# A change to a kernel

A Trainium2 kernel in raw Bass. Each change is traced through the code before it is run; then its result is given, and at the end why.

## The inputs

From the reference program:

~~~python
D_MODEL = 1024
BATCH = 1
SEQ = 1024
DEPTH = 1
D_MIX = D_MODEL
D_ATTN = D_MIX // 2
D_POOL = D_MIX - D_ATTN
HEAD_DIM = 64
N_Q_HEADS = D_ATTN // HEAD_DIM
N_KV_HEADS = 2
Q_PER_KV = N_Q_HEADS // N_KV_HEADS
D_KV = N_KV_HEADS * HEAD_DIM
WINDOW = 128
BLOCK = 128
N_BUCKETS = 32
MAX_DISTANCE = 128
POOL_WINDOWS = (2, 4, 8, 16)
N_POOL_GROUPS = len(POOL_WINDOWS)
POOL_GROUP = D_POOL // N_POOL_GROUPS
D_IN = 2 * D_ATTN + 2 * D_KV + 2 * D_POOL
EPS = 1e-6
NEG = -1e30
CHUNK = 64
N_PREV_CHUNKS = 8
BAND_CHUNKS = N_PREV_CHUNKS + 1
N_HEADS = 16
D_ATTN_2 = N_HEADS * HEAD_DIM
D_CONV = D_MODEL
CONV_WIDTH = 3
MAX_REL = 256
D_FF = 4 * D_MODEL
N_BRANCHES = 2
NEG_INF = -1e30
_drawn_inputs = setup_inputs
def setup_inputs(seed=0):
    out = dict(first_inputs(seed))
    for name, value in second_inputs(seed + 1).items():
        if name != "x":
            out[name + "_2"] = value
    return out
def setup_inputs(seed=0):
    import zlib
    import numpy as np
    out = dict(_drawn_inputs(seed))
    spreads = {}
    factors = {'attn_sink': 8.0,
     'q_norm_g_2': 8.0,
     'k_norm_g_2': 8.0,
     'rel_bias_2': 3.345,
     'conv_b_2': 7.381,
     'b_gate_2': 8.0}
    for name, (base, spread) in spreads.items():
        noise = np.random.default_rng([zlib.crc32(name.encode()), seed]).standard_normal(out[name].shape)
        drawn = base * np.exp(spread * noise) if base else spread * noise
        out[name] = __import__('jax').numpy.asarray(drawn.astype(out[name].dtype))
    for name, factor in factors.items():
        out[name] = (out[name] * factor).astype(out[name].dtype)
    return out
~~~

## The kernel

This version passes the check below. Parts that the changes do not touch are left out, as marked.

~~~python
import concourse.bass as bass
from concourse import mybir
from contextlib import ExitStack
import numpy as np
P = 128
T = 1024
NT = T // P
D = 1024
KB = D // P
CW = 256
HD = 64
EPS = 1e-6
# ... lines 13 to 19 left out
    def __init__(self, eng, sem, base=0):
        self.eng, self.sem, self.base, self.n = eng, sem, base, 0
# ... lines 22 to 27 left out
class Tally:
    def __init__(self, sem):
        self.sem, self.base = sem, 0
    def at(self, n):
        return self.sem, self.base + n
def program(nc, io, out):
    ctx = ExitStack()
    with ctx:
        def sb(stack, name, shape, dt=F32):
            return stack.enter_context(nc.sbuf_tensor(name, shape, dt))
        def sem(name):
            return ctx.enter_context(nc.semaphore(name))
# ... lines 40 to 42 left out
        gup1 = dram("gup1_fm", (1536, T))
# ... lines 44 to 50 left out
        a_hi = sb(ctx, "a_hi", [P, KB, T], F32R)
        a_lo = sb(ctx, "a_lo", [P, KB, T], F32R)
# ... lines 53 to 55 left out
        res = sb(ctx, "res", [P, 8, T])
# ... lines 57 to 59 left out
        ps = ctx.enter_context(nc.psum_tensor("ps", [P, 8, 512], F32))
# ... lines 61 to 83 left out
        def load_weights(sp, first, last):
            for s0, s1, w, row0, col0 in segs:
                lo, hi = max(s0, first), min(s1, last)
# ... lines 87 to 120 left out
            def _(sp):
                load_weights(sp, start + 2, min(start + count + 2, N_CHUNKS))
            @block.gpsimd
            def _(pool):
                split_weights(pool, start + 1, min(start + count + 1, N_CHUNKS), start, used)
# ... lines 126 to 152 left out
        def phase_fm(start, count, dst, conv=None):
# ... lines 154 to 157 left out
            with ExitStack() as mem, nc.Block() as block:
# ... lines 159 to 172 left out
                def _(pe):
                    pe_fm(pe, start, count, u0)
# ... lines 175 to 206 left out
                if conv is not None:
                    @block.vector
                    def _(dve):
                        dve.sem_inc(c_st[0], 16)
                        dve.sem_inc(c_st[1], 16)
                        link = Chain(dve, c_self)
                        link(nc.vector.memset(cu[:, 0:2], 0.0))
                        dve.wait_ge(c_par, 32)
                        with dve.Fori(0, count // 2) as i:
                            link = Chain(dve, c_self, i * 16 + 1)
# ... lines 217 to 229 left out
        def phase_fm_gated(start, row0, add):
# ... lines 231 to 233 left out
            with ExitStack() as mem, nc.Block() as block:
# ... lines 235 to 237 left out
                g_in = [sem(f"gate_in{row0}_{s}") for s in range(2)]
                b_in, gated = sem(f"gate_b_in{row0}"), sem(f"gated{row0}")
# ... lines 240 to 242 left out
                def _(pe):
                    pe_fm(pe, start, count, u0)
                @block.scalar
                def _(act):
                    act.dma_start(gb[:, :], io["b_gate_2"]).then_inc(b_in, 16)
                    act.wait_ge(b_in, 16)
                    with act.Fori(0, count) as i:
                        for s in range(2):
                            act.wait_ge(ev_fm, i * 2 + (u0 + s + 3))
                            act.dma_start(gt[:, s, :], gate2[bass.ds(i * (2 * P) + (row0 + s * P), P), :]).then_inc(g_in[s], 16)
                        for s in range(2):
                            act.wait_ge(g_in[s], (i + 1) * 16)
                            nc.scalar.activation(gt[:, s, :], gt[:, s, :], ACT.Sigmoid,
                                                 bias=gb[:, bass.ds(i * 2 + (row0 // P + s), 1)]).then_inc(gated, 1)
                @block.vector
                def _(dve):
                    with dve.Fori(0, count // 2) as i:
                        for q in range(4):
                            u = i * 4 + (u0 + q)
                            dve.wait_ge(gated, i * 4 + (q + 1))
                            dve.wait_ge(mm_fm, u + 1)
                            dst = res[:, bass.ds(i * 4 + q, 1), :].rearrange("p a n -> p (a n)")
                            if not add:
                                nc.vector.tensor_tensor(dst, both_banks(q), gt[:, q % 2, :], ALU.mult).then_inc(ev_fm, 1)
                            else:
                                nc.vector.tensor_tensor(tmp[:, :], both_banks(q), gt[:, q % 2, :], ALU.mult).then_inc(ev_fm, 1)
                                dve.wait_ge(ev_fm, u + 5)
                                nc.vector.tensor_tensor(dst, dst, tmp[:, :], ALU.add).then_inc(self_, 1)
                                dve.wait_ge(self_, i * 4 + (q + 1))
# ... lines 272 to 297 left out
        def phase_tm(start, sections, dst, finish=None):
# ... lines 299 to 305 left out
            with ExitStack() as mem, nc.Block() as block:
# ... lines 307 to 324 left out
                def _(pe):
                    each_chunk(pe, lambda j, q, before, col, normed:
                               tm_chunk(pe, j + start, (start + q) % 2, j + c0, a_hi, a_lo))
                @block.vector
                def _(dve):
                    def chunk(j, q, before, col, normed):
                        dve.wait_ge(st_tm[q], (before + (v0[q] + 1)) * 16)
                        for t in range(NT):
                            dve.wait_ge(mm_tm, j * 8 + (c0 * 8 + t + 1))
                            nc.vector.tensor_copy(stage[:, q, t, :], ps[:, t, 0:CW]).then_inc(ev_tm, 1)
                        if normed:
                            rows = stage[:, q, :, :].rearrange("p t (h d) -> p (t h) d", d=HD)
                            link = Chain(dve, h_self, j * 6)
                            dve.wait_ge(ev_tm, j * 8 + (c0 * 8 + 16))
                            link(nc.vector.tensor_tensor(square[:, :, :], rows, rows, ALU.mult))
                            nc.vector.tensor_reduce(hst[:, 0, :], square[:, :, :], axis=AX.X, op=ALU.add).then_inc(h_sq, 1)
# ... lines 341 to 346 left out
                            nc.vector.tensor_tensor(hst[:, 5, :], hst[:, 4, :], hst[:, 2, :], ALU.mult).then_inc(h_done, 1)
                            dve.wait_ge(h_done, j * 2 + 1)
                            nc.vector.tensor_tensor(rows, rows, hst[:, 5, :].unsqueeze(2).to_broadcast([P, NT * heads, HD]),
                                                    ALU.mult).then_inc(h_done, 1)
# ... lines 351 to 353 left out
                def _(act):
                    def chunk(j, q, before, col, normed):
                        if normed:
                            act.wait_ge(h_sq, j + 1)
                            nc.scalar.activation(hst[:, 1, :], hst[:, 0, :], ACT.Sqrt, scale=1.0 / HD,
                                                 bias=eps_t[:, :]).then_inc(h_root, 1)
                            act.wait_ge(h_done, j * 2 + 2)
                        else:
                            act.wait_ge(ev_tm, j * 8 + (c0 * 8 + 16))
                        act.dma_start(dst_v[:, :, bass.ds(col, CW)], stage[:, q, :, :]).then_inc(st_tm[q], 16)
                    each_chunk(act, chunk)
                    for q in range(2):
                        act.wait_ge(st_tm[q], 16 * (tm_stores[q] + 1))
                    if finish is not None:
                        act.wait_ge(*finish)
# ... lines 369 to 372 left out
        with ExitStack() as mem, nc.Block() as block:
# ... lines 374 to 381 left out
            def _(sp):
                load_weights(sp, 0, 2)
            @block.gpsimd
            def _(pool):
                nc.gpsimd.memset(zero[:, :], 0.0).then_inc(made, 1)
                nc.gpsimd.memset(eps_t[:, :], EPS).then_inc(made, 1)
                nc.gpsimd.memset(ident[:, :], 0.0).then_inc(made, 1)
                pool.wait_ge(made, 3)
                nc.gpsimd.affine_select(out=ident[:, :], in_=ident[:, :], compare_op=ALU.not_equal, fill=1.0,
                                        base=0, pattern=[[-1, P]], channel_multiplier=1).then_inc(made, 1)
                split_weights(pool, 0, 1, 0, None)
                pool.wait_ge(made, 4)
            @block.scalar
            def _(act):
                act.dma_start(tab2[:, :], io["rel_rev_2"]).then_inc(tab_in, 16)
                act.dma_start(tab1[:, :], io["rel_bias"]).then_inc(tab_in, 16)
                act.dma_start(onehot[:, :], io["onehot"]).then_inc(tab_in, 16)
                act.sem_inc(ev_fm, 4)
                act.sem_inc(st_fm[0], 16)
                act.sem_inc(st_fm[1], 16)
            @block.tensor
            def _(pe):
                pe.wait_ge(tab_in, 48)
                nc.tensor.matmul(ps[0:8, 0, 0:257], tab1[:, :], onehot[:, :], start=True, stop=True).then_inc(e_mm, 1)
            @block.vector
            def _(dve):
                dve.sem_inc(ev_tm, 8)
                dve.sem_inc(st_tm[0], 16)
                dve.sem_inc(st_tm[1], 16)
                nc.vector.memset(e1[:, :], NEG).then_inc(e_done, 1)
                nc.vector.memset(e2[:, :], 0.0).then_inc(e_done, 1)
                dve.wait_ge(tab_in, 48)
                dve.wait_ge(e_done, 2)
                nc.vector.tensor_copy(e2[:, 0:383], tab2[:, 0:1].to_broadcast([16, 383])).then_inc(e_done, 1)
                nc.vector.tensor_copy(e2[:, 383:767], tab2[:, 0:384]).then_inc(e_done, 1)
                dve.wait_ge(e_mm, 1)
                nc.vector.tensor_copy(e1[:, 127:384], ps[0:8, 0, 0:257]).then_inc(e_done, 2)
# ... lines 419 to 421 left out
        row_in = [Tally(sem(f"row_in{s}")) for s in range(4)]
        n_dve, n_normed, n_turned = (Tally(sem(n)) for n in ("n_dve", "n_normed", "n_turned"))
        n_hi, n_lo = Tally(sem("n_hi")), Tally(sem("n_lo"))
        def phase_norm(name, x_src, gain, out_start=None, post_gain=None, x_dst=None, next_start=None, next_dst=None, next_col=0,
# ... lines 426 to 434 left out
            with ExitStack() as mem, nc.Block() as block:
# ... lines 436 to 448 left out
                def _(sp):
                    for t in range(NT):
                        if t >= 4:
                            sp.wait_ge(*row_in[t % 4].at(16))
                        sp.dma_start(res[:, t, :], x_src[t * P:(t + 1) * P, :]).then_inc(row_in[t % 4].sem, 16)
                        if t == 0:
                            sp.dma_start(g_pre[:, :], gain.partition_broadcast(P)).then_inc(n_gain_in.sem, 16)
                            if post:
                                sp.dma_start(g_post[:, :], post_gain.partition_broadcast(P)).then_inc(n_gain_in.sem, 16)
                    if meanwhile is not None:
                        meanwhile(sp)
                    if count:
                        load_weights(sp, start + 2, start + count + 2)
                if count:
                    @block.gpsimd
                    def _(pool):
                        split_weights(pool, start + 1, start + count + 1, start, used, rolled=False)
# ... lines 466 to 469 left out
                def _(act):
                    n_self = [0]
                    def stats(src, t, j):
# ... lines 473 to 475 left out
                        act.wait_ge(*n_sq.at(n_self[0]))
                        nc.scalar.activation(st[:, 1:2], st[:, 0:1], ACT.Sqrt, scale=1.0 / D,
                                             bias=eps_t[:, :]).then_inc(n_root.sem, 1)
                    def x_stats(t):
                        if leads:
                            act.wait_ge(*n_added.at(t + 1))
                        else:
                            act.wait_ge(*row_in[t % 4].at(16 * (t // 4 + 1)))
                        if x_dst is not None:
                            act.dma_start(x_dst[t * P:(t + 1) * P, :], res[:, t, :]).then_inc(n_stored.sem, 16)
                        stats(res[:, t, :], t, norms - 1)
                    for s in range(first, steps + 1):
# ... lines 488 to 493 left out
                        if 0 <= t < NT:
                            act.wait_ge(*n_turned.at(t + 1))
                            nc.scalar.activation(a_hi[:, :, t * P:(t + 1) * P], both(t), ACT.Copy).then_inc(n_hi.sem, 1)
                        t = s - 9
                        if follows and 0 <= t < NT:
                            act.wait_ge(*n_pair.at(2 * t + 2))
                            nc.scalar.activation(stage[:, t, :], ps[:, 4 + t % 4, :], ACT.Copy).then_inc(n_pair_out.sem, 1)
                            act.wait_ge(*n_pair_out.at(t + 1))
                            act.dma_start(next_dst[t * P:(t + 1) * P, next_col:next_col + 2 * CW], stage[:, t, :]).then_inc(n_stored.sem, 16)
                    stores = (NT if x_dst is not None else 0) + (NT if follows else 0)
                    if stores:
                        act.wait_ge(*n_stored.at(16 * stores))
                @block.vector
                def _(dve):
                    link = Chain(dve, n_dve.sem, n_dve.base)
                    def rstd(t, j):
# ... lines 510 to 513 left out
                        dve.wait_ge(*n_root.at(order))
# ... lines 515 to 530 left out
                    if leads:
                        for c in range(3):
                            for t in range(NT):
                                if c == 0 and not post:
                                    dve.wait_ge(*row_in[t % 4].at(16 * (t // 4 + 1)))
                                unit_out(c, t)
                    dve.wait_ge(*n_gain_in.at(32 if post else 16))
                    for s in range(first, steps):
# ... lines 539 to 544 left out
                        if post and 0 <= t < NT:
# ... lines 546 to 548 left out
                            dve.wait_ge(*row_in[t % 4].at(16 * (t // 4 + 1)))
                            nc.vector.tensor_tensor(res[:, t, :], res[:, t, :], mt[:, t, :], ALU.add).then_inc(n_added.sem, 1)
                        t = s - 2
                        if 0 <= t < NT:
                            r = rstd(t, norms - 1)
                            if leads:
                                dve.wait_ge(*n_added.at(t + 1))
                            else:
                                dve.wait_ge(*row_in[t % 4].at(16 * (t // 4 + 1)))
                            nc.vector.scalar_tensor_tensor(mt[:, t, :], res[:, t, :], r, g_pre[:, :],
                                                           ALU.mult, ALU.mult).then_inc(n_normed.sem, 1)
                        t = s - lag - 1
                        if 0 <= t < NT:
                            dve.wait_ge(*n_hi.at(t + 1))
                            nc.vector.tensor_tensor(a_lo[:, :, t * P:(t + 1) * P], both(t),
                                                    a_hi[:, :, t * P:(t + 1) * P].bitcast(F32), ALU.subtract).then_inc(n_lo.sem, 1)
                    chained[0] = link.n
                @block.tensor
                def _(pe):
# ... lines 568 to 571 left out
                    for s in range(first, steps):
                        if leads and s < NT:
                            before = 2 * 8 + 4 + s if s < 4 else 3 * 8 + s - 4
                            pe.wait_ge(ev_tm, 8 + c0 * 8 + before + 1)
                            tm_unit(s, 4 + s % 4, 0, (out_start + 3) % 2, a_hi, a_lo, range(KB)).then_inc(mm_tm, 1)
                        t = s - 8
                        if follows and 0 <= t < NT:
                            if t == 0:
                                pe.wait_ge(split_done, next_start + 2)
                            pe.wait_ge(*n_lo.at(t + 1))
                            if t >= 4:
                                pe.wait_ge(*n_pair_out.at(t - 3))
                            elif leads:
                                pe.wait_ge(ev_tm, 8 + c0 * 8 + 3 * 8 + 4 + t + 1)
                            for q in range(2):
                                tm_unit(t, 4 + t % 4, q * CW, (next_start + q) % 2, a_hi, a_lo, range(KB)).then_inc(n_pair.sem, 1)
                        t = s - lag
                        if 0 <= t < NT:
                            pe.wait_ge(*n_normed.at(t + 1))
                            if t >= 2:
                                pe.wait_ge(*n_lo.at(t - 1))
# ... lines 593 to 602 left out
        def phase_attention(name, pairs, src, q_col, k_col, v_col, grouped, back, fwd, ext, norm_gains, sinks,
# ... lines 604 to 610 left out
            with ExitStack() as mem, nc.Block() as block:
# ... lines 612 to 634 left out
                scored, shifted, exped, scaled = S("scored"), S("shifted"), S("exped"), S("scaled")
                turned, hi_p, lo_p = S("turned"), S("hi_p"), S("lo_p")
# ... lines 637 to 671 left out
                def _(pe):
# ... lines 673 to 683 left out
                    def turn(i, m):
                        k0, k1 = window(m % 8)
                        pe.wait_ge(scaled, i * STEPS + (m + 1))
# ... lines 687 to 750 left out
                def _(act):
# ... lines 752 to 764 left out
                    def round_hi(head, slot, r):
                        act.wait_ge(turned_r, head * 2 + (r + 1))
                        cols = slice(r * 512, (r + 1) * 512)
                        nc.scalar.activation(q_st[0:HD, slot, cols], ps[0:HD, T_BANK, :], ACT.Copy,
                                             scale=gains[0:HD, 0:1])
# ... lines 770 to 773 left out
                    def v_high(head, slot):
                        act.wait_ge(head_in, (head + 1) * 48)
                        nc.scalar.activation(v_st[:, slot, :, 0:HD], v_raw[:, :, :], ACT.Copy).then_inc(hi_v, 1)
# ... lines 777 to 789 left out
                    def body(i, first, last, gemm, gemm_before):
                        for n in range(STEPS + 2 if last else STEPS):
# ... lines 792 to 804 left out
                            if evacuate and n % 2 == 0:
# ... lines 806 to 808 left out
                                nc.scalar.activation(stage[:, x % 2, :], ps[:, G_BANK + x % 2, :], ACT.Copy).then_inc(ev_h, 1)
# ... lines 810 to 814 left out
                            if n <= STEPS and not (first and n < 1):
# ... lines 816 to 818 left out
                                for sl, cnt, bank, cols in pt_groups(m):
                                    ins = nc.scalar.activation(pt_hi[:, sl:sl + cnt, cols],
                                                               ps[:, bank, 0:cnt * P].rearrange("p (j n) -> p j n", n=P),
                                                               ACT.Copy)
                                ins.then_inc(hi_p, 1)
                            if n % 2 and not (first and n < 2):
# ... lines 825 to 827 left out
                                nc.scalar.activation(o_tmp[:, :], ps[HD:P, O_BANK, 0:256], ACT.Copy).then_inc(o_half, 1)
# ... lines 829 to 844 left out
                def _(dve):
# ... lines 846 to 855 left out
                    if normed:
                        nc.vector.tensor_scalar(gains[0:HD, :], gains[0:HD, :], 0.125, None, ALU.mult).then_inc(const_ok, 1)
# ... lines 858 to 861 left out
                    def round_lo(head, slot, r):
                        dve.wait_ge(hi_r, head * 2 + (r + 1))
                        cols = slice(r * 512, (r + 1) * 512)
                        nc.vector.scalar_tensor_tensor(q_st[HD:P, slot, cols], ps[0:HD, T_BANK, :], gains[0:HD, 0:1],
                                                       q_st[0:HD, slot, cols].bitcast(F32), ALU.mult, ALU.subtract)
                        for side in range(2):
                            ins = nc.vector.scalar_tensor_tensor(k_lo[side * HD:(side + 1) * HD, slot, cols],
                                                                 ps[HD:P, T_BANK, :], gains[HD:P, 0:1],
                                                                 k_hi[HD:P, slot, cols].bitcast(F32),
                                                                 ALU.mult, ALU.subtract)
                        ins.then_inc(lo_r, 1)
                    def v_low(head, slot):
                        dve.wait_ge(hi_v, head + 1)
                        nc.vector.tensor_tensor(v_st[:, slot, :, HD:P], v_raw[:, :, :],
                                                v_st[:, slot, :, 0:HD].bitcast(F32), ALU.subtract)
# ... lines 877 to 879 left out
                    PER = STEPS * (4 if sinks is not None else 2)
                    def body(i, first, last, gemm, gemm_before):
                        link = Chain(dve, dve_self, i * PER)
                        for n in range(STEPS + 2 if last else STEPS):
                            hh, nn = n // 8, n % 8
                            if n < STEPS:
# ... lines 886 to 892 left out
                                if not (first and n < 2):
                                    dve.wait_ge(turned, i * STEPS + (n - 1))
                                dve.wait_ge(scored, i * STEPS + (n + 1))
                                nc.vector.memset(st[:, s, 6:7], 0.0)
                                link(nc.vector.tensor_tensor_reduce(out=tile_view(prob, s, 0, nk), in0=score_view(nk),
                                                                    in1=tile_view(bias, hh, off, nk), scale=1.0,
                                                                    scalar=-3.0e38, op0=ALU.add, op1=ALU.max,
                                                                    accum_out=st[:, s, 0:1]))
                                if sinks is not None:
                                    link(nc.vector.tensor_tensor(st[:, s, 0:1], st[:, s, 0:1],
                                                                 sink_t[:, bass.ds(i * 2 + hh, 1)], ALU.max))
                                nc.vector.tensor_scalar(st[:, s, 1:2], st[:, s, 0:1], -1.0, None, ALU.mult).then_inc(shifted, 1)
                                total = st[:, s, 2:3]
                                if normed:
                                    dve.wait_ge(exped, i * STEPS + (n + 1))
                                else:
                                    dve.wait_ge(exped, i * (2 * STEPS) + (2 * n + 2))
                                    total = st[:, s, 5:6]
                                    link(nc.vector.tensor_tensor(total, st[:, s, 2:3], st[:, s, 4:5], ALU.add))
                                link(nc.vector.reciprocal(st[:, s, 3:4], total))
                                nc.vector.tensor_scalar(prob[:, s, 0:w], prob[:, s, 0:w], st[:, s, 3:4], None,
                                                        ALU.mult).then_inc(scaled, 1)
                            if n <= STEPS and not (first and n < 1):
                                m = n - 1
                                dve.wait_ge(hi_p, i * STEPS + (m + 1))
                                for sl, cnt, bank, cols in pt_groups(m):
                                    ins = nc.vector.tensor_tensor(pt_lo[:, sl:sl + cnt, cols],
                                                                  ps[:, bank, 0:cnt * P].rearrange("p (j n) -> p j n", n=P),
                                                                  pt_hi[:, sl:sl + cnt, cols].bitcast(F32), ALU.subtract)
                                ins.then_inc(lo_p, 1)
                            if n % 2 and not (first and n < 2):
                                m = n - 2
                                h, g = m % STEPS // 8, (m % 8) // 2
                                dve.wait_ge(o_half, i * 8 + (m // 2 + 1))
                                pair = i + (m // STEPS)
                                out_rows = res[h * HD:(h + 1) * HD, bass.ds(pair, 1), g * 256:(g + 1) * 256]
                                nc.vector.tensor_tensor(out_rows.rearrange("p a n -> p (a n)"), ps[0:HD, O_BANK, 0:256],
                                                        o_tmp[:, :], ALU.add).then_inc(o_done, 1)
                            if n < STEPS and not (last and n >= 8):
                                head, slot = i * 2 + (hh + 1), (hh + 1) % 2
                                if nn == 5:
                                    v_low(head, slot)
                                if nn in (3, 6):
                                    round_lo(head, slot, nn // 4)
                        if not last:
                            link.close(PER)
# ... lines 939 to 979 stand in the diff
                    for g in range(4):
# ... lines 981 to 1058 stand in the diff
                    tile = sb(mem, f"split_in_{name}", [P, 2, T])
                    @block.sync
                    def _(sp):
                        for j in range(KB):
                            if j >= 2:
                                sp.wait_ge(*n_lo.at(j - 1))
                            sp.dma_start(tile[:, j % 2, :], src[j * P:(j + 1) * P, :]).then_inc(row_in[j % 2].sem, 16)
                def row(j):
                    return res[:, j, :] if src is None else tile[:, j % 2, :]
                @block.scalar
                def _(act):
                    for j in range(KB):
                        if src is not None:
                            act.wait_ge(*row_in[j % 2].at(16 * (j // 2 + 1)))
                        nc.scalar.activation(a_hi[:, j, :], row(j), ACT.Copy).then_inc(n_hi.sem, 1)
                @block.vector
                def _(dve):
                    for j in range(KB):
                        dve.wait_ge(*n_hi.at(j + 1))
                        nc.vector.tensor_tensor(a_lo[:, j, :], row(j), a_hi[:, j, :].bitcast(F32),
                                                ALU.subtract).then_inc(n_lo.sem, 1)
            n_hi.base += KB
            n_lo.base += KB
            for s in range(2):
                row_in[s].base += 16 * KB // 2 if src is not None else 0
        def phase_mlp():
            start = W_MLP[0][0]
            u0, c0 = fm_units[0], tm_chunks[0]
            with ExitStack() as mem, nc.Block() as block:
                u_hi = sb(mem, "u_hi", [P, KB, T], F32R)
                u_lo = sb(mem, "u_lo", [P, KB, T], F32R)
                tmp = sb(mem, "mlp_tmp", [P, T])
                relued, squared, u_h, u_l = sem("relued"), sem("squared"), sem("u_h"), sem("u_l")
                o_st = sem("o_st")
                @block.sync
                def _(sp):
                    load_weights(sp, start + 2, N_CHUNKS)
                    for t in range(NT):
                        sp.wait_ge(ev_tm, 8 + c0 * 8 + 15 * 8 + t + 1)
                        sp.dma_start(out[0, t * P:(t + 1) * P, :], res[:, t, :]).then_inc(o_st, 16)
                    sp.wait_ge(o_st, 16 * NT)
                @block.gpsimd
                def _(pool):
                    def one(i, n, last=False):
                        slot = (start + n) % 2
                        pool.wait_ge(raw_in, i * 128 + (start + n + 1) * 16)
                        j = n - 2
# ... lines 1106 to 1111 left out
                        nc.gpsimd.tensor_tensor(w_hi[slot][:, :, :], w_raw[:, :, :],
                                                zero[:, 0:1].unsqueeze(2).to_broadcast([P, KB, CW]),
                                                ALU.add).then_inc(hi_done, 1)
                        pool.wait_ge(hi_done, i * 8 + (start + n + 1))
                        nc.gpsimd.tensor_tensor(w_lo[slot][:, :, :], w_raw[:, :, :], w_hi[slot][:, :, :].bitcast(F32),
                                                ALU.subtract).then_inc(split_done, 1)
# ... lines 1118 to 1123 left out
                def _(pe):
                    with pe.Fori(0, 4) as i:
                        n0, ug, cg = i * 8 + start, i * 8 + u0, i * 4 + c0
                        pe.wait_ge(ev_tm, i * 32 + (c0 * 8 + 8))
                        for q in range(8):
                            fm_unit(pe, i * 8 + (start + q // 2), (start + q // 2) % 2, q % 2, i * 8 + (u0 + q), q % 4)
                        for c in range(4):
                            late = None
                            if c == 0:
                                pe.wait_ge(u_l, i * 8 + 7)
                                late = lambda: pe.wait_ge(u_l, i * 8 + 8)
                            tm_chunk(pe, i * 8 + (start + 4 + c), (start + 4 + c) % 2, i * 4 + (c0 + c), u_hi, u_lo, late)
                @block.scalar
                def _(act):
                    with act.Fori(0, 4) as i:
                        for q in range(8):
                            act.wait_ge(mm_fm, i * 8 + (u0 + q + 1))
                            if q:
                                act.wait_ge(u_l, i * 8 + q)
                            nc.scalar.activation(tmp[:, :], both_banks(q % 4), ACT.Relu).then_inc(ev_fm, 1)
                            act.wait_ge(squared, i * 8 + (q + 1))
                            nc.scalar.activation(u_hi[:, q, :], tmp[:, :], ACT.Copy).then_inc(u_h, 1)
                @block.vector
                def _(dve):
                    with dve.Fori(0, 4) as i:
                        for q in range(8):
                            dve.wait_ge(ev_fm, i * 8 + (u0 + q + 5))
                            nc.vector.tensor_tensor(tmp[:, :], tmp[:, :], tmp[:, :], ALU.mult).then_inc(squared, 1)
                            dve.wait_ge(u_h, i * 8 + (q + 1))
                            nc.vector.tensor_tensor(u_lo[:, q, :], tmp[:, :], u_hi[:, q, :].bitcast(F32),
                                                    ALU.subtract).then_inc(u_l, 1)
                        for c in range(4):
                            for t in range(NT):
                                dve.wait_ge(mm_tm, i * 32 + (c0 * 8 + c * 8 + t + 1))
                                dst = res[:, t, c * CW:(c + 1) * CW]
                                nc.vector.tensor_tensor(dst, ps[:, t, 0:CW], dst, ALU.add).then_inc(ev_tm, 1)
        x_in = io["x"][0]
        def store_diagonals(sp):
            sp.dma_start(ext1, e1[:, :].unsqueeze(1).to_broadcast([8, P, 768])).then_inc(e_st, 16)
            sp.dma_start(ext2, e2[:, :].unsqueeze(1).to_broadcast([16, P, 768])).then_inc(e_st, 16)
# ... lines 1164 to 1166 left out
        phase_attention("a1", 4, qkv1, 0, 512, 640, True, 1, 1, ext1, None, io["attn_sink"], W_GUP1, 3, gup1)
# ... lines 1168 to 1181 left out
def t5_onehot():
    picks = np.zeros((32, 257), np.float32)
    for r in range(-128, 129):
# ... lines 1185 to 1187 left out
        else:
            bucket = 8
            while bucket < 15 and n ** 8 >= 8 ** 8 * 16 ** (bucket - 7):
# ... lines 1191 to 1193 left out
def pool_counts():
    inv = np.zeros((4, 16), np.float32)
    for g, w in enumerate((2, 4, 8, 16)):
        left, right = w // 2, w - 1 - w // 2
        for n, t in enumerate(list(range(8)) + list(range(T - 8, T))):
            inv[g, n] = 1.0 / (min(t + right + 1, T) - max(t - left, 0))
# ... lines 1200 to 1227 left out
~~~

## The check

Each version is built for the chip and then run in the instruction-level simulator with its race detector on. The run must end, and the outputs must be finite and agree with the reference within bounds. A version can fail by a data race, a semaphore race, a deadlock, NaN or inf, wrong values, a read of memory that it has not written, or a refusal by the build. The simulator fills memory that was never written with NaN and refuses most reads of bytes that still belong to an earlier tile.

## Change 1, to the kernel above

~~~diff
--- before.py
+++ after.py
@@ -939,41 +939,51 @@
                     pair_loop(dve, body)
         def phase_mix1():
             windows = (2, 4, 8, 16)
+            slots = 6
             with ExitStack() as mem, nc.Block() as block:
-                gin = sb(mem, "mix_gate", [P, 2, T])
-                uin = sb(mem, "mix_u", [P, 2, T])
-                pad = sb(mem, "mix_pad", [P, 2, T + 16])
+                gate = sb(mem, "mix_gate", [P, slots, T])
+                u = sb(mem, "mix_u", [P, 4, T + 16])
+                sums = sb(mem, "mix_sums", [P, 2, T + 16])
+                y = sb(mem, "mix_y", [P, T])
                 y_hi = sb(mem, "mix_y_hi", [P, T], F32R)
                 y_lo = sb(mem, "mix_y_lo", [P, T], F32R)
-                y = sb(mem, "mix_y", [P, T])
                 inv = sb(mem, "mix_inv", [P, 4, 16])
                 pw = sb(mem, "mix_pw", [P, 4, P])
                 pw_hi = sb(mem, "mix_pw_hi", [P, 4, P], F32R)
                 pw_lo = sb(mem, "mix_pw_lo", [P, 4, P], F32R)
                 psc = sb(mem, "mix_scale", [P, 4])
-                par = sem("mix_par")
-                g_in = [sem("mix_g_in0"), sem("mix_g_in1")]
+                par, self_ = sem("mix_par"), sem("mix_self")
                 u_in = [sem("mix_u_in0"), sem("mix_u_in1")]
-                silued, prod, hi, lo = sem("mix_silued"), sem("mix_prod"), sem("mix_hi"), sem("mix_lo")
-                self_, pw_ok, yh, yl, pooled, scaled = (sem("mix_self"), sem("mix_pw_ok"), sem("mix_yh"), sem("mix_yl"),
-                                                        sem("mix_pooled"), sem("mix_scaled"))
-                pw_h = sem("mix_pw_h")
-                ydone = sem("mix_ydone")
+                silued = sem("mix_silued")
+                prod_a, hi_a = sem("mix_prod_a"), sem("mix_hi_a")
+                prod_p, hi_p = sem("mix_prod_p"), sem("mix_hi_p")
+                pw_h, pw_ok = sem("mix_pw_h"), sem("mix_pw_ok")
+                ydone, yh, yl, pooled = sem("mix_ydone"), sem("mix_yh"), sem("mix_yl"), sem("mix_pooled")
                 @block.sync
                 def _(sp):
+                    def load_u(g):
+                        if g >= 2:
+                            sp.wait_ge(u_in[g % 2], 16)
+                        sp.dma_start(u[:, g, 8:T + 8], gup1[512 + g * P:512 + (g + 1) * P, :]).then_inc(u_in[g % 2], 16)
+                    def load_gate(j):
+                        row = j * P if j < 4 else 1024 + (j - 4) * P
+                        if j >= 4:
+                            sp.wait_ge(*row_in[j % 4].at(16))
+                        if j >= slots:
+                            sp.wait_ge(prod_a, j - slots + 1)
+                        sp.dma_start(gate[:, j % slots, :], gup1[row:row + P, :]).then_inc(row_in[j % 4].sem, 16)
+                    load_u(0)
+                    load_gate(0)
+                    load_u(1)
                     sp.dma_start(inv[:, :, :], io["pool_inv"].partition_broadcast(P)).then_inc(par, 16)
                     sp.dma_start(pw[:, :, :], io["pool_w"].rearrange("g c d -> c g d")).then_inc(par, 16)
                     sp.dma_start(psc[:, :], io["pool_scale"]).then_inc(par, 16)
-                    for j in range(8):
-                        row = j * P if j < 4 else 1024 + (j - 4) * P
-                        if j >= 2:
-                            sp.wait_ge(prod, j - 1)
-                        sp.dma_start(gin[:, j % 2, :], gup1[row:row + P, :]).then_inc(g_in[j % 2], 16)
-                        if j >= 4:
-                            g = j - 4
-                            if g >= 2:
-                                sp.wait_ge(ydone, g - 1)
-                            sp.dma_start(uin[:, g % 2, :], gup1[512 + g * P:512 + (g + 1) * P, :]).then_inc(u_in[g % 2], 16)
+                    for j in range(1, 4):
+                        load_gate(j)
+                    for g in (2, 3):
+                        load_u(g)
+                    for j in range(4, 8):
+                        load_gate(j)
                 @block.tensor
                 def _(pe):
                     pe.wait_ge(pw_ok, 1)
@@ -981,78 +991,113 @@
                         pe.wait_ge(yl, g + 1)
                         b = 2 * (g % 2)
                         if g >= 2:
-                            pe.wait_ge(scaled, g - 1)
+                            pe.wait_ge(prod_p, g - 1)
                         last = three_passes(lambda h: ps[:, b + h, :], pw_hi[:, g, :], pw_lo[:, g, :],
                                             lambda h: y_hi[:, h * 512:(h + 1) * 512],
                                             lambda h: y_lo[:, h * 512:(h + 1) * 512], (0, 1), True, True)
                         last.then_inc(pooled, 1)
                 @block.scalar
                 def _(act):
+                    def silu(j):
+                        act.wait_ge(*row_in[j % 4].at(16 * (j // 4 + 1)))
+                        nc.scalar.activation(gate[:, j % slots, :], gate[:, j % slots, :], ACT.Silu).then_inc(silued, 1)
+                    def y_high(g):
+                        act.wait_ge(ydone, g + 1)
+                        if g:
+                            act.wait_ge(pooled, g)
+                        nc.scalar.activation(y_hi[:, :], y[:, :], ACT.Copy).then_inc(yh, 1)
+                    def high(j):
+                        done, out_sem, n = (prod_a, hi_a, j + 1) if j < 4 else (prod_p, hi_p, j - 3)
+                        act.wait_ge(done, n)
+                        nc.scalar.activation(a_hi[:, j, :], res[:, j, :], ACT.Copy).then_inc(out_sem, 1)
+                    silu(0)
+                    silu(1)
+                    y_high(0)
                     act.wait_ge(par, 48)
                     nc.scalar.activation(pw_hi[:, :, :], pw[:, :, :], ACT.Copy).then_inc(pw_h, 1)
-                    for j in range(8):
-                        if j >= 4:
-                            act.wait_ge(ydone, j - 3)
-                            if j > 4:
-                                act.wait_ge(pooled, j - 4)
-                            nc.scalar.activation(y_hi[:, :], y[:, :], ACT.Copy).then_inc(yh, 1)
-                        act.wait_ge(g_in[j % 2], 16 * (j // 2 + 1))
-                        nc.scalar.activation(gin[:, j % 2, :], gin[:, j % 2, :], ACT.Silu).then_inc(silued, 1)
-                        if j >= 4:
-                            act.wait_ge(pooled, j - 3)
-                            b = 2 * (j % 2)
-                            nc.scalar.activation(res[:, j, :], ps[:, b:b + 2, :].rearrange("p b n -> p (b n)"), ACT.Copy,
-                                                 scale=psc[:, j - 4:j - 3]).then_inc(scaled, 1)
-                        act.wait_ge(prod, j + 1)
-                        nc.scalar.activation(a_hi[:, j, :], res[:, j, :], ACT.Copy).then_inc(hi, 1)
+                    silu(2)
+                    silu(3)
+                    high(0)
+                    y_high(1)
+                    silu(4)
+                    high(1)
+                    silu(5)
+                    y_high(2)
+                    high(2)
+                    high(4)
+                    silu(6)
+                    high(3)
+                    y_high(3)
+                    high(5)
+                    silu(7)
+                    high(6)
+                    high(7)
+                @block.gpsimd
+                def _(pool):
+                    for j in range(5):
+                        if j < 4:
+                            pool.wait_ge(silued, j + 1)
+                            nc.gpsimd.tensor_tensor(res[:, j, :], res[:, j, :], gate[:, j, :], ALU.mult).then_inc(prod_a, 1)
+                        if j:
+                            pool.wait_ge(hi_a, j)
+                            nc.gpsimd.tensor_tensor(a_lo[:, j - 1, :], res[:, j - 1, :], a_hi[:, j - 1, :].bitcast(F32),
+                                                    ALU.subtract)
                 @block.vector
                 def _(dve):
                     link = Chain(dve, self_)
-                    dve.wait_ge(par, 48)
-                    for s in range(2):
-                        link(nc.vector.memset(pad[:, s, 0:8], 0.0))
-                        link(nc.vector.memset(pad[:, s, T + 8:T + 16], 0.0))
-                    dve.wait_ge(pw_h, 1)
-                    nc.vector.tensor_tensor(pw_lo[:, :, :], pw[:, :, :], pw_hi[:, :, :].bitcast(F32),
-                                            ALU.subtract).then_inc(pw_ok, 1)
-                    for j in range(8):
-                        if j >= 4:
-                            g = j - 4
-                            w = windows[g]
-                            u = uin[:, g % 2, :]
-                            dve.wait_ge(u_in[g % 2], 16 * (g // 2 + 1))
-                            cur = 0
-                            link(nc.vector.tensor_copy(pad[:, 0, 8:T + 8], u))
-                            span = 1
-                            while span < w:
-                                n = T + 16 - 2 * span + 1
-                                if span > 1 or True:
-                                    n = min(n, T + 16 - span)
-                                link(nc.vector.tensor_tensor(pad[:, 1 - cur, 0:n], pad[:, cur, 0:n],
-                                                             pad[:, cur, span:n + span], ALU.add))
-                                cur = 1 - cur
-                                span *= 2
-                            left = w // 2
-                            if g >= 1:
-                                dve.wait_ge(yh, g)
-                                dve.wait_ge(yl, g)
-                            summed = pad[:, cur, 8 - left:8 - left + T]
-                            link(nc.vector.tensor_scalar(y[:, 8:T - 8], summed[:, 8:T - 8], 1.0 / w, None, ALU.mult))
-                            link(nc.vector.tensor_tensor(y[:, 0:8], summed[:, 0:8], inv[:, g, 0:8], ALU.mult))
-                            link(nc.vector.tensor_tensor(y[:, T - 8:T], summed[:, T - 8:T], inv[:, g, 8:16], ALU.mult))
-                            nc.vector.tensor_tensor(y[:, :], y[:, :], u, ALU.subtract).then_inc(ydone, 1)
-                            link(nc.vector.memset(pad[:, 0, 0:8], 0.0))
-                            link(nc.vector.memset(pad[:, 0, T + 8:T + 16], 0.0))
-                            dve.wait_ge(yh, g + 1)
-                            if g >= 1:
-                                dve.wait_ge(pooled, g)
-                            nc.vector.tensor_tensor(y_lo[:, :], y[:, :], y_hi[:, :].bitcast(F32), ALU.subtract).then_inc(yl, 1)
-                            dve.wait_ge(scaled, g + 1)
+                    def window_mean(g):
+                        w = windows[g]
+                        dve.wait_ge(u_in[g % 2], 16 * (g // 2 + 1))
+                        source, span, side = u[:, g, :], 1, 0
+                        while span < w:
+                            n = T + 17 - 2 * span
+                            link(nc.vector.tensor_tensor(sums[:, side, 0:n], source[:, 0:n], source[:, span:n + span], ALU.add))
+                            source, side = sums[:, side, :], 1 - side
+                            span *= 2
+                        summed = source[:, 8 - w // 2:8 - w // 2 + T]
+                        if g:
+                            dve.wait_ge(yh, g)
+                        else:
+                            dve.wait_ge(par, 48)
+                        link(nc.vector.tensor_tensor(y[:, 0:8], summed[:, 0:8], inv[:, g, 0:8], ALU.mult))
+                        link(nc.vector.tensor_tensor(y[:, T - 8:T], summed[:, T - 8:T], inv[:, g, 8:16], ALU.mult))
+                        link(nc.vector.tensor_tensor(y[:, 0:8], y[:, 0:8], u[:, g, 8:16], ALU.subtract))
+                        link(nc.vector.tensor_tensor(y[:, T - 8:T], y[:, T - 8:T], u[:, g, T:T + 8], ALU.subtract))
+                        nc.vector.scalar_tensor_tensor(y[:, 8:T - 8], summed[:, 8:T - 8], 1.0 / w, u[:, g, 16:T],
+                                                       ALU.mult, ALU.subtract).then_inc(ydone, 1)
+                    def gated(g):
+                        j = 4 + g
+                        dve.wait_ge(pooled, g + 1)
                         dve.wait_ge(silued, j + 1)
-                        nc.vector.tensor_tensor(res[:, j, :], res[:, j, :], gin[:, j % 2, :], ALU.mult).then_inc(prod, 1)
-                        dve.wait_ge(hi, j + 1)
-                        nc.vector.tensor_tensor(a_lo[:, j, :], res[:, j, :], a_hi[:, j, :].bitcast(F32),
-                                                ALU.subtract).then_inc(lo, 1)
+                        b = 2 * (g % 2)
+                        nc.vector.scalar_tensor_tensor(res[:, j, :], ps[:, b:b + 2, :].rearrange("p b n -> p (b n)"),
+                                                       psc[:, g:g + 1], gate[:, j % slots, :],
+                                                       ALU.mult, ALU.mult).then_inc(prod_p, 1)
+                    def low(g):
+                        dve.wait_ge(hi_p, g + 1)
+                        nc.vector.tensor_tensor(a_lo[:, 4 + g, :], res[:, 4 + g, :], a_hi[:, 4 + g, :].bitcast(F32),
+                                                ALU.subtract)
+                    link(nc.vector.memset(u[:, :, 0:8], 0.0))
+                    link(nc.vector.memset(u[:, :, T + 8:T + 16], 0.0))
+                    for g in range(4):
+                        window_mean(g)
+                        if g == 0:
+                            dve.wait_ge(pw_h, 1)
+                            nc.vector.tensor_tensor(pw_lo[:, :, :], pw[:, :, :], pw_hi[:, :, :].bitcast(F32),
+                                                    ALU.subtract).then_inc(pw_ok, 1)
+                        if g:
+                            gated(g - 1)
+                        dve.wait_ge(yh, g + 1)
+                        if g:
+                            dve.wait_ge(pooled, g)
+                        nc.vector.tensor_tensor(y_lo[:, :], y[:, :], y_hi[:, :].bitcast(F32), ALU.subtract).then_inc(yl, 1)
+                        if g:
+                            dve.wait_ge(yl, g + 1)
+                            low(g - 1)
+                    gated(3)
+                    low(3)
+            for r in row_in:
+                r.base += 32
         def phase_split(name, src=None):
             with ExitStack() as mem, nc.Block() as block:
                 if src is not None:
~~~

### Trace

1. Hunks in order.
   - Allocation: `gate` [P,6,T], `u` [P,4,T+16] and `sums` [P,2,T+16] replace `gin`, `uin` and `pad`. `g_in`, `prod`, `hi`, `lo` and `scaled` go; `prod_a`, `hi_a`, `prod_p` and `hi_p` come.
   - `sync`: loads are reordered through `load_u` and `load_gate`, and gates count on `row_in[0..3]`.
   - `tensor`: the bank reuse wait becomes `pe.wait_ge(prod_p, g - 1)`.
   - `scalar`: a hand-written order of `silu`, `y_high` and `high`.
   - `gpsimd`: a new block doing products and low parts for rows 0..3.
   - `vector`: `window_mean`, `gated` and `low`.
   - Tail: `r.base += 32` on each `row_in`.

2. Space. The three replaced buffers held 8192 + 8192 + 8320 = 24704 bytes per partition. The new ones hold 24576 + 16640 + 8320 = 49536. With y, y_hi, y_lo (12288), inv (256), pw's three (6144) and psc (16), the phase takes 68240 bytes. `phase_mlp` takes 32768 + 32768 + 4096 = 69632 on top of the same persistent buffers and passes, so the new total fits.

3. Gate loads. Can slot 0 be overwritten while in use? Gate 6 goes to slot 0 after `sp.wait_ge(prod_a, j - slots + 1)`, which is `prod_a` >= 1, met by Pool's product of row 0. Gate 7 waits for 2. Each `row_in[s]` gets loads s and s+4, and the second is issued after `sp.wait_ge(*row_in[j % 4].at(16))`. `silu(j)` waits for 16 or 32 above the base. The tail adds 32 for two loads, so the counts agree.

4. `u` loads. `u_in[0]` counts groups 0 and 2, and the second is issued after 16 has arrived. The DMA writes columns 8..T+7; the memsets write 0..7 and T+8..T+15, which are disjoint bytes.

5. Window bounds. For w = 16 the lengths n are 1039, 1037, 1033 and 1025, and the right-hand reads end at 1040, 1039, 1037 and 1033. Each lies inside what the previous pass wrote. `summed` starts at 0 and ends at 1024. For w = 2, n = 1039 and `summed` covers 7..1030. No unwritten column is read.

6. Reuse of `y`, `y_hi`, `y_lo` and `sums`. Before group g rewrites `sums`, the DVE has met `yh` >= g, which follows `ydone`, incremented by the last reader. Could group 1 overwrite `y` while `y_lo` of group 0 still reads it, given that the old wait on `yl` is gone? Two linked adds stand between them, issued after that read on the same engine. The Trainium skill's PSUM page calls the VectorE queue strict FIFO. The Chain body is not printed; on its evident use, waiting on the later add covers the earlier read. For later groups `dve.wait_ge(yl, g + 1)` is explicit. `y_high(g)` and the `y_lo` write both wait for `pooled` >= g.

7. PE and PSUM. Group 2 returns to banks 0 and 1 after `prod_p` >= 1, from `gated(0)`, the only reader of those banks. `gated` has one PSUM input, and its gate is in SBUF, so the VectorE limit of one PSUM tensor input is kept. Pool's operands `res`, `gate`, `a_hi` and `a_lo` are all SBUF.

8. Pool. Trip 0 needs `silued` >= 1 and gives `prod_a` = 1. Trip 1 needs `silued` >= 2, gives 2, then waits for `hi_a` >= 1 from `high(0)`. The last trip, j = 4, only waits for `hi_a` >= 4. ACT's `high(0)` needs `prod_a` >= 1, which precedes it. This pair alone makes no cycle.

9. Progress of ACT and DVE, first trip. ACT runs `silu(0)`, `silu(1)`, then `y_high(0)`, which needs `ydone` >= 1. DVE's `window_mean(0)` needs only `u_in[0]` and `par`, so it gives `ydone` = 1. ACT then gives `yh` = 1 and `pw_h` = 1. DVE computes `pw_lo` and `y_lo`, with `pw_ok` = 1 and `yl` = 1. PE gives `pooled` = 1. ACT continues through `silu(2)`, `silu(3)` and `high(0)`.

10. Second trip, g = 1. `window_mean(1)` meets `yh` >= 1 and gives `ydone` = 2. ACT passes `y_high(1)` with `ydone` 2 and `pooled` 1, giving `yh` = 2, then `silu(4)`, giving `silued` = 5. DVE's `gated(0)` meets `pooled` >= 1 and `silued` >= 5, so `prod_p` = 1. DVE writes `y_lo`, `yl` = 2, and PE gives `pooled` = 2. ACT runs `high(1)` (Pool has `prod_a` >= 2) and `silu(5)`.

11. Is `low(0)` able to start? In trip g = 1 DVE reaches `low(g - 1)`, whose first line is `dve.wait_ge(hi_p, g + 1)` with argument 0, so it needs `hi_p` >= 1. The only increments of `hi_p` come from `high(j)` with j >= 4, and the first is `high(4)`. In ACT's list the order is `silu(5)`, `y_high(2)`, `high(2)`, `high(4)`. `y_high(2)` begins with `act.wait_ge(ydone, g + 1)`, which is `ydone` >= 3.

12. Who gives `ydone` = 3? Only `window_mean(2)`, at the head of DVE's trip g = 2, after `low(0)` in the same stream. DVE holds at `hi_p` >= 1 with `hi_p` = 0; ACT holds at `ydone` >= 3 with `ydone` = 2. Neither can pass its own wait, and Pool, PE and SP increment neither semaphore. The same shape stands again for `low(1)`: it needs `high(5)`, behind `y_high(3)`, which needs `window_mean(3)`.

13. Could other engines stall earlier or mask it? PE then waits for `yl` >= 3. Pool finishes row 2's product and waits for `hi_a` >= 3, behind ACT. SP has its `prod_a` counts and finishes. All remaining waits trace back to the ACT and DVE pair, whatever the timings.

14. Weighing. The space, counts and PSUM reuse close on printed lines; buffer reuse rests also on the Chain body, which is not printed. The wait cycle between `y_high(2)` and `low(0)` is met on every schedule in this phase, before any output is complete. The forecast is a deadlock.

Verdict before the run: it deadlocks (chance of passing: 2 in 100).

### Result

The version deadlocked.

~~~text
DeadlockException: Deadlock detected!
simulate(): machine quiescent with 11 timeline(s) still parked — deadlock:
  Core 0: ACT waits for DVE, DVE waits for ACT.
  The program has branches, so an instruction said to be still to come may never run.
  Core 0: ACT is stuck at I-4382 (EventSemaphore, just before kernel.py:1008): mix_ydone (Sem167) is 2 and must be >= 3. DVE I-4484 (TensorScalarPtr, kernel.py:1066) would add 1, but comes 9 instructions after I-4467, where DVE is stuck; 1 more instruction would add to it.
  Core 0: DVE is stuck at I-4467 (TensorTensor, kernel.py:1078): mix_hi_p (Sem164) is 0 and must be >= 1. ACT I-4387 (Activation, kernel.py:1012) would add 1, but comes 3 instructions after I-4382, where ACT is stuck; 3 more instructions would add to it.
  Core 0: PL is stuck at I-4418 (TensorTensor, kernel.py:1043): mix_hi_a (Sem162) is 2 and must be >= 3. ACT I-4385 (Activation, kernel.py:1012) would add 1, but comes 2 instructions after I-4382, where ACT is stuck; 1 more instruction would add t
~~~

## Trying a fix

Steps 11 and 12 found this cycle: ACT at `mix_ydone` 2 of 3 in `y_high(2)`, DVE at `mix_hi_p` 0 of 1 in `low(0)`. PL's `mix_hi_a`, 2 of 3, follows from ACT. The message is cut within the PL line. `high(5)` behind `y_high(3)` repeats the slip.

~~~diff
--- before.py
+++ after.py
@@ -1023,11 +1023,11 @@
                     high(1)
                     silu(5)
+                    high(4)
                     y_high(2)
                     high(2)
-                    high(4)
                     silu(6)
                     high(3)
+                    high(5)
                     y_high(3)
-                    high(5)
                     silu(7)
                     high(6)
~~~

`high(4)` needs only `prod_p` 1 from `gated(0)`, and `high(5)` needs `prod_p` 2 from `gated(1)`; both precede the matching `low`. `silu(6)` stays before `gated(2)`, and `high(6)` follows `y_high(3)` without a cycle. Counts, increment order and space stay as they were. The remaining risk is a fault that the deadlock hid: reuse of `y` in group 1, or the low parts without an increment. Both have in-order precedents or look covered by the block's end. Chance of passing: 86 in 100.

The patched version passed the check.

The run confirms that, with `high(4)` and `high(5)` moved up, the phase finishes in the simulator; the patched version was not run on a chip. The patch cures both waits, and neither move was tested alone. It keeps every part of the change and moves two calls in ACT's stream only; the DVE's stream, in which `window_mean(2)` stands behind `low(0)`, is as the change wrote it. Moving `low(0)` behind `window_mean(2)` and `low(1)` behind `window_mean(3)` would cut the same cycles from the DVE's side. That the block's end covers the low parts rests on code that is not printed.

## Why change 1 failed

The rule comes from the code, and the message names the pair: each engine runs its own stream in order, so a wait is never met when its increment lies behind another wait that can be met only after the first one has passed.

In the earlier kernel ACT issued row j's `a_hi` copy, which increments `hi`, before waiting for the next group's `ydone`. A chip would hang too, since the cycle lies in the program's own waits and holds for any timing.

The trace in hindsight. The forecast was right, by the true cause. Steps 11 and 12 decided it.

Step 13 is false in "Pool finishes row 2's product and waits for `hi_a` >= 3". That wait is in trip j = 3, after row 3's product. `silued` is 6 by then, so `prod_a` has reached 4, and Pool waits to form row 2's low part.

Step 6 rested on the left-out Chain body for group 1's rewrite of `y`. The patched version leaves those lines as they were, with `dve.wait_ge(yl, g + 1)` for later groups. That it passed supports the step in the simulator only.

To carry over. When the order of calls on an engine changes, list the streams side by side and check, for each cross-engine wait, that its increment does not stand behind a wait that needs, directly or through other engines, a later line of the waiting stream.
